# A change to a kernel

A Trainium2 kernel in Tile for eight cores. Each change is traced through the code before it is run; then its result is given, and at the end why.

## The inputs

From the reference program:

~~~python
D_MODEL = 2048
BATCH = 1
SEQ = 512
DEPTH = 1
CHUNK = 64
Q_BLOCK = 128
SB_HEADS = 8
SB_HEAD_DIM = 128
SB_WIDTH = SB_HEADS * SB_HEAD_DIM
SGU_GROUPS = 8
SGU_GROUP_DIM = 128
SGU_WIDTH = SGU_GROUPS * SGU_GROUP_DIM
SGU_LEN = 128
D_FF = 4 * D_MODEL
IN_COLS = 3 * SB_WIDTH + 2 * SGU_WIDTH + 2 * D_MODEL
EPS = 1e-6
kernel_name = "hybrid_stickbreak_sgu_block"
_drawn_inputs = setup_float32
def setup_float32(seed: int = 0) -> dict:
    key = jax.random.key(0)
    ks = jax.random.split(key, 16)
    f32 = jnp.float32
    nrm = lambda k, shape, s: jax.random.normal(k, shape, f32) * s
    return {
        "x": nrm(ks[0], (BATCH, SEQ, D_MODEL), 1.0),
        "g_mix": 1.0 + nrm(ks[1], (DEPTH, D_MODEL), 0.05),
        "w_in": nrm(ks[2], (DEPTH, D_MODEL, IN_COLS), D_MODEL ** -0.5),
        "g_q": 1.0 + nrm(ks[3], (DEPTH, SB_HEADS, SB_HEAD_DIM), 0.05),
        "g_k": 1.0 + nrm(ks[4], (DEPTH, SB_HEADS, SB_HEAD_DIM), 0.05),
        "sgu_ln_g": 1.0 + nrm(ks[5], (DEPTH, SGU_WIDTH), 0.05),
        "sgu_ln_b": nrm(ks[6], (DEPTH, SGU_WIDTH), 0.02),
        "w_spatial": nrm(ks[7], (DEPTH, SGU_GROUPS, SGU_LEN, SGU_LEN), SGU_LEN ** -0.5),
        "b_spatial": 1.0 + nrm(ks[8], (DEPTH, SGU_GROUPS, SGU_LEN), 0.05),
        "w_oa": nrm(ks[9], (DEPTH, SB_WIDTH, D_MODEL), SB_WIDTH ** -0.5),
        "w_ob": nrm(ks[10], (DEPTH, SGU_WIDTH, D_MODEL), SGU_WIDTH ** -0.5),
        "w_out": nrm(ks[11], (DEPTH, D_MODEL, D_MODEL), D_MODEL ** -0.5),
        "g_ff": 1.0 + nrm(ks[12], (DEPTH, D_MODEL), 0.05),
        "w_ff1": nrm(ks[13], (DEPTH, D_MODEL, D_FF), D_MODEL ** -0.5),
        "w_ff2": nrm(ks[14], (DEPTH, D_FF, D_MODEL), D_FF ** -0.5),
    }
def setup_float32(seed=0):
    import zlib
    import numpy as np
    out = dict(_drawn_inputs(seed))
    spreads = {}
    factors = {'g_q': 7.947, 'g_k': 7.617, 'sgu_ln_g': 3.799, 'sgu_ln_b': 8.0, 'b_spatial': 3.626}
    for name, (base, spread) in spreads.items():
        noise = np.random.default_rng([zlib.crc32(name.encode()), seed]).standard_normal(out[name].shape)
        drawn = base * np.exp(spread * noise) if base else spread * noise
        out[name] = __import__('jax').numpy.asarray(drawn.astype(out[name].dtype))
    for name, factor in factors.items():
        out[name] = (out[name] * factor).astype(out[name].dtype)
    return out
def setup_inputs():
    return {k: jnp.asarray(v).astype(jnp.bfloat16) for k, v in setup_float32(0).items()}
~~~

## The kernel

This version passes the check below.

~~~python
import concourse.bass as bass
from concourse import mybir
BF = mybir.dt.bfloat16
F32 = mybir.dt.float32
ALU = mybir.AluOpType
ACT = mybir.ActivationFunctionType
CORES = ("core_a", "core_b", "hbm")
GROUPS = [list(range(8))]
EPS = 1e-6
NEG = -30000.0
def input_shard_spec():
    return {
        "x": (None, None, CORES),
        "g_mix": (None, CORES),
        "g_q": (None, CORES, None),
        "g_k": (None, CORES, None),
        "sgu_ln_g": (None, CORES),
        "sgu_ln_b": (None, CORES),
        "w_spatial": (None, CORES, None, None),
        "b_spatial": (None, CORES, None),
        "w_oa": (None, None, CORES),
        "w_ob": (None, None, CORES),
        "w_out": (None, None, CORES),
        "g_ff": (None, CORES),
        "w_ff1": (None, None, CORES),
        "w_ff2": (None, None, CORES),
    }
def kernel(tc, ins, outs):
    nc = tc.nc
    PE, V, S, G, SP = nc.tensor, nc.vector, nc.scalar, nc.gpsimd, nc.sync
    out = outs[0]
    x = ins["x"]
    ET = mybir.EngineType
    DEP = mybir.DependencyInfo(mybir.DependencyClass.Sync, mybir.DependencyReason.DATA)
    with (
        tc.sbuf_pool(name="const", bufs=1) as cp,
        tc.sbuf_pool(name="acts", bufs=1) as ap_,
        tc.sbuf_pool(name="tmp", bufs=4) as tp,
        tc.psum_pool(name="mm", bufs=4) as mmp,
        tc.psum_pool(name="zz", bufs=2) as zzp,
        tc.psum_pool(name="sm", bufs=2) as smp,
        tc.manual_schedule(engines={ET.PE, ET.Activation, ET.DVE, ET.SP}),
    ):
        last = {}
        T = {}
        waiting = []
        def defer(n, fn):
            waiting.append([n, fn])
        def MM(*a, **k):
            last["pe"] = PE.matmul(*a, **k)
            for w in waiting:
                w[0] -= 1
            while waiting and waiting[0][0] <= 0:
                waiting.pop(0)[1]()
        def TR(*a):
            last["pe"] = PE.transpose(*a)
        def mm(dt=F32, shape=None):
            return mmp.tile(shape or [128, 512], dt, name="mm", tag="mm")
        def sm(shape, dt=F32):
            return smp.tile(shape, dt, name="sm", tag="sm")
        def A(i, shape, name):
            return ap_.tile(shape, BF, name=name, tag=f"A{i}")
        xo = ap_.tile([128, 4, 256], BF, name="xo")
        xr = x[0].rearrange("(t p) c -> p t c", p=128)
        S.dma_start(out=xo[:, 0:1], in_=xr[:, 0:1])
        S.dma_start(out=xo[:, 1:4], in_=xr[:, 1:4])
        pid = SP.partition_id()
        w_in = ins["w_in"]
        sp_loads = []
        def load_win(tile, c0, col, n, halves=(0, 1)):
            for kh in halves:
                d = SP.dma_start(
                    out=tile[:, kh * 8:(kh + 1) * 8, c0:c0 + n],
                    in_=w_in[0, kh * 1024:(kh + 1) * 1024, bass.ds(pid * n + col, n)].rearrange("(k p) c -> p k c", p=128),
                )
                sp_loads.append(d)
        pc = cp.tile([128, 2], BF, name="pc")
        S.dma_start(out=pc[:], in_=ins["g_mix"][0, :].rearrange("(k p) -> p k", p=128))
        S.preload_act_table_set("gelu_and_others")
        cols = cp.tile([128, 6], BF, name="cols")
        zer = cp.tile([128, 512], BF, name="zer")
        onesf = cp.tile([128, 128], F32, name="onesf")
        V.memset(onesf[:], 1.0)
        V.memset(zer[:], 0.0)
        identf = cp.tile([128, 128], F32, name="identf")
        G.affine_select(out=identf[:], in_=onesf[:], compare_op=ALU.is_equal, fill=0.0, base=0, pattern=[[-1, 128]], channel_multiplier=1)
        ident = cp.tile([128, 128], BF, name="ident")
        id_op = V.tensor_copy(ident[:], identf[:])
        mhalf = cp.tile([128, 4], F32, name="mhalf")
        V.memset(mhalf[:], -0.5)
        w_ga = A(4, [128, 16, 256], "w_ga")
        w_vv = A(5, [128, 16, 256], "w_vv")
        w_qk = A(6, [128, 16, 256], "w_qk")
        w_gb = A(7, [128, 16, 256], "w_gb")
        w_u = ap_.tile([128, 16, 128], BF, name="w_u", tag="G0")
        def load_ga(k0, k1):
            return SP.dma_start(
                out=w_ga[:, k0:k1, :],
                in_=w_in[0, k0 * 128:k1 * 128, bass.ds(pid * 256 + 5120, 256)].rearrange("(k p) c -> p k c", p=128),
            )
        load_ga(0, 8)
        load_ga(8, 14)
        def load_rest():
            first = len(sp_loads)
            load_win(w_qk, 0, 0, 128)
            load_win(w_qk, 128, 1024, 128)
            for kh in range(2):
                load_win(w_vv, 0, 2048, 128, (kh,))
                load_win(w_vv, 128, 4096, 128, (kh,))
            load_win(w_u, 0, 3072, 128)
            load_win(w_gb, 0, 7168, 256)
            tc.add_manual_dep(sp_loads[first].ins, last["pe"].ins.name, DEP, reason="the x exchange goes first")
        wsp = cp.tile([128, 128], BF, name="wsp")
        rows = cp.tile([128, 128], BF, name="rows")
        def load_small(after, pairs):
            for d_, s_ in pairs:
                d = S.dma_start(out=d_, in_=s_)
                tc.add_manual_dep(d.ins, after.ins.name, DEP, reason="the x exchange goes first")
        spatial_loads = (
            (wsp[:], ins["w_spatial"][0, 0, :, :]),
            (rows[:], ins["b_spatial"][0, 0, :].partition_broadcast(128)),
        )
        col_loads = (
            (cols[:, 0:1], ins["g_q"][0, :, :].rearrange("o p -> p o")),
            (cols[:, 1:2], ins["g_k"][0, :, :].rearrange("o p -> p o")),
            (cols[:, 2:3], ins["sgu_ln_g"][:, :].rearrange("o p -> p o")),
            (cols[:, 3:5], ins["g_ff"][0, :].rearrange("(k p) -> p k", p=128)),
            (cols[:, 5:6], ins["sgu_ln_b"][:, :].rearrange("o p -> p o")),
        )
        w_ab = ap_.tile([128, 2, 8, 256], BF, name="w_ab", tag="w_ab")
        w_ob, w_oa = w_ab[:, 0], w_ab[:, 1]
        w1 = [ap_.tile([128, 16, 256], BF, name=f"w1_{i}") for i in range(4)]
        w2 = [ap_.tile([128, 8, 2, 256], BF, name="w2_0")]
        queue = []
        def later(dst, src):
            queue.append((dst, src))
        def halves(tile, src, n):
            r = src.rearrange("(k p) c -> p k c", p=128)
            for kh in range(2):
                later(tile[:, kh * n:(kh + 1) * n, :], r[:, kh * n:(kh + 1) * n, :])
        halves(w_ob, ins["w_ob"][0], 4)
        halves(w_oa, ins["w_oa"][0], 4)
        def later_wo():
            T["w_o"] = ap_.tile([128, 16, 256], BF, name="w_o", tag="w_o")
            r_ = ins["w_out"][0].rearrange("(k p) c -> p k c", p=128)
            for kh in (1, 0):
                queue.insert(4, (T["w_o"][:, kh * 8:(kh + 1) * 8, :], r_[:, kh * 8:(kh + 1) * 8, :]))
        for i in range(4):
            halves(w1[i], ins["w_ff1"][0, :, i * 256:(i + 1) * 256], 8)
        def later_w2(i):
            for j in range(2):
                later(w2[i][:, :, j, :], ins["w_ff2"][0].rearrange("(r f j p) c -> p f j r c", r=8, f=4, j=2, p=128)[:, i, j])
        def pace(n=1):
            for _ in range(n):
                if queue:
                    dst, src = queue.pop(0)
                    d = SP.dma_start(out=dst, in_=src)
                    tc.add_manual_dep(d.ins, last["pe"].ins.name, DEP, reason="pace the weight loads")
        pc2 = cp.tile([128, 8], F32, name="pc2")
        gq = cp.tile([128, 1], F32, name="gq")
        trif = cp.tile([128, 128], F32, name="trif")
        tri = cp.tile([128, 128], BF, name="tri")
        mask = cp.tile([128, 384], BF, name="mask")
        nones = cp.tile([128, 128], BF, name="nones")
        epsc = cp.tile([128, 1], F32, name="epsc")
        nident = cp.tile([128, 128], BF, name="nident")
        onesm = cp.tile([128, 128], BF, name="onesm")
        gk, lng, gff, nlnb = pc2[:, 1:2], pc2[:, 2:3], pc2[:, 3:5], pc2[:, 6:7]
        G.affine_select(out=trif[:], in_=onesf[:], compare_op=ALU.is_ge, fill=0.0, base=0, pattern=[[-1, 128]], channel_multiplier=1)
        def warmup(warm, n):
            for _ in range(n):
                PE.matmul(warm[:], zer[:, 0:128], zer[:], start=True, stop=True)
        def more_consts():
            V.tensor_scalar(tri[:], trif[:], -1.0, None, ALU.mult)
            V.memset(mask[:, 128:256], 1.0)
            for c0 in (0, 256):
                V.tensor_scalar(mask[:, c0:c0 + 128], trif[:], -1.0, 1.0, ALU.mult, ALU.add)
            V.memset(epsc[:], EPS)
            V.memset(onesm[:], 1.0 / 128.0)
        cur = {}
        def open_group(outs_, n):
            cur["cm"] = tc.collective(replica_groups=GROUPS, shared_outs=outs_, sems=n)
            cur["cc"] = cur["cm"].__enter__()
            cur["i"] = 0
        def close_group():
            cur["cm"].__exit__(None, None, None)
        def allgather(dst, src, how="R p f -> S p R f"):
            cc, i = cur["cc"], cur["i"]
            cur["i"] += 1
            cc.remote_dma_broadcast_einops(dst, src, remote_sem=cc.sems[i], repeat=how)
            cc.wait_inc(cc.sems[i], 16, acquire=[dst])
        xT = [A(2, [128, 2, 8, 256], "xT0"), A(3, [128, 2, 8, 264], "xT1")]
        x_snd = ap_.tile([128, 1032], BF, name="x_snd", tag="xsnd")
        ssq = cp.tile([128, 4], F32, name="ssq")
        ssq_all = xT[1][:, 1, :, 256:264]
        r = cp.tile([128, 4], F32, name="r")
        rT = cp.tile([128, 512], F32, name="rT")
        def xk(h, k):
            return xT[h][:, :, k // 2, (k % 2) * 128:(k % 2) * 128 + 128]
        def xkt(tb, k):
            return xT[tb // 2][:, tb % 2, k // 2, (k % 2) * 128:(k % 2) * 128 + 128]
        def prep(tb):
            pt = mm(BF, [128, 2, 128])
            for m in range(2):
                TR(pt[:, m, :], xo[:, tb, m * 128:(m + 1) * 128], ident[:])
            d = V.tensor_tensor(x_snd[:, tb * 256:tb * 256 + 256].rearrange("p (m t) -> p m t", m=2), pt[:], pc[:].unsqueeze(2).to_broadcast([128, 2, 128]), ALU.mult)
            jk = tp.tile([128, 256], BF, name="jk0", tag="jk", bufs=2)
            S.activation(jk[:], xo[:, tb, :], ACT.Square, accum_out=ssq[:, tb:tb + 1])
            n = 256
            if tb == 3:
                n = 264
                V.tensor_copy(x_snd[:, 1024:1028], ssq[:])
                V.tensor_tensor(x_snd[:, 1028:1032], ssq[:], x_snd[:, 1024:1028], ALU.subtract)
            if tb < 2:
                for e in range(2):
                    allgather(xT[0][:, tb].rearrange("p r (m t) -> p r m t", m=2)[:, :, :, e * 64:e * 64 + 64],
                              x_snd[:, tb * 256:tb * 256 + 256].rearrange("p (m t) -> p m t", m=2)[:, :, e * 64:e * 64 + 64], "R p m t -> S p R m t")
            else:
                allgather(xT[1][:, tb - 2, :, 0:n], x_snd[:, tb * 256:tb * 256 + n])
            return d
        def stat():
            V.tensor_reduce(r[:], ssq_all.rearrange("p r (e t) -> p t r e", e=2), mybir.AxisListType.XY, ALU.add)
            V.tensor_scalar(r[:], r[:], 1.0 / 2048.0, EPS, ALU.mult, ALU.add)
            G.tensor_tensor(r[:], r[:], mhalf[:], ALU.pow)
        rd = [cp.tile([128, 2, 128], BF, name=f"rd{h}") for h in range(2)]
        def rdiag(h):
            for b in range(2):
                rc = r[:, 2 * h + b:2 * h + b + 1]
                V.tensor_scalar(rd[h][:, b], nident[:], rc, None, ALU.mult)
        def rbc(h):
            ps = sm([128, 256])
            MM(ps[:], nones[:], rd[h][:].rearrange("p a b -> p (a b)"), start=True, stop=True)
            V.tensor_copy(rT[:, hs(h)], ps[:])
        def hs(h):
            return slice(h * 256, h * 256 + 256)
        def rTb(h):
            return rT[:, hs(h)].unsqueeze(1).to_broadcast([128, 2, 256])
        def proj(ps, w, h, m):
            for k in range(16):
                MM(ps, w[:, k, m * 128:(m + 1) * 128], xk(h, k), start=(k == 0), stop=(k == 15))
        tga = ap_.tile([128, 2, 2, 256], F32, name="tga")
        tgb = ap_.tile([128, 2, 2, 256], F32, name="tgb")
        def gate_evac(ps, tg, h):
            V.tensor_tensor(tg[:, h], ps[:], rTb(h), ALU.mult)
        def gate_tanh(tg, h):
            S.activation(tg[:, h], tg[:, h], ACT.Tanh, scale=0.5)
        v_sb = ap_.tile([128, 4, 128], BF, name="v_sb")
        vg = ap_.tile([128, 4, 128], F32, name="vg")
        st = cp.tile([128, 4, 2], F32, name="st")
        def vv(tb):
            ps = mm(F32, [128, 256])
            for k in range(16):
                MM(ps[:], xkt(tb, k), w_vv[:, k, :], start=(k == 0), stop=(k == 15))
            S.mul(vg[:, tb, :], ps[:, 128:256], r[:, tb:tb + 1])
            V.tensor_scalar(v_sb[:, tb, :], ps[:, 0:128], r[:, tb:tb + 1], None, ALU.mult)
        def vgelu():
            for tb in range(4):
                S.activation(vg[:, tb, :], vg[:, tb, :], ACT.Gelu, accum_out=st[:, tb, 0:1])
                jk = tp.tile([128, 128], F32, name="jk", tag="jk", bufs=2)
                V.scalar_tensor_tensor(jk[:], vg[:, tb, :], 1.0, vg[:, tb, :], ALU.mult, ALU.mult, accum_out=st[:, tb, 1:2])
        st_all = cp.tile([128, 8, 8], F32, name="st_all")
        tot = cp.tile([128, 8], F32, name="tot")
        mom = cp.tile([128, 4], F32, name="mom")
        rstd = cp.tile([128, 4], F32, name="rstd")
        vn = ap_.tile([128, 4, 128], BF, name="vn")
        def ln_exchange():
            allgather(st_all[:], st[:].rearrange("p a b -> p (a b)"))
        def ln_stats():
            V.tensor_reduce(tot[:], st_all[:].rearrange("p r a -> p a r"), mybir.AxisListType.X, ALU.add)
            V.scalar_tensor_tensor(rstd[:], tot[:, 0:8:2], 1.0 / 1048576.0, tot[:, 0:8:2], ALU.mult, ALU.mult)
            V.scalar_tensor_tensor(rstd[:], tot[:, 1:8:2], 1.0 / 1024.0, rstd[:], ALU.mult, ALU.subtract)
            V.tensor_scalar(rstd[:], rstd[:], 0.0, EPS, ALU.max, ALU.add)
            G.tensor_tensor(rstd[:], rstd[:], mhalf[:], ALU.pow)
            V.tensor_scalar(mom[:], tot[:, 0:8:2], 1.0 / 1024.0, None, ALU.mult)
        def ln_apply():
            for tb in range(4):
                V.tensor_scalar(vn[:, tb, :], vg[:, tb, :], mom[:, tb:tb + 1], rstd[:, tb:tb + 1], ALU.subtract, ALU.mult)
        wT = cp.tile([128, 128], BF, name="wT")
        bias2 = cp.tile([128, 128], F32, name="bias2")
        def spatial_consts():
            V.tensor_copy(pc2[:, 0:6], cols[:])
            V.tensor_scalar(gq[:], pc2[:, 0:1], 128.0 ** -0.5, None, ALU.mult)
            V.tensor_scalar(nlnb, pc2[:, 5:6], -1.0, None, ALU.mult)
        def spatial_consts1():
            ps = sm([128, 128], BF)
            TR(ps[:], wsp[:], ident[:])
            V.tensor_copy(wT[:], ps[:])
            V.memset(wT[64:128, 0:64], 0.0)
        def spatial_consts2():
            ps = sm([128, 128])
            MM(ps[:], nones[:], wT[:], start=True, stop=True)
            V.scalar_tensor_tensor(bias2[:], ps[:], nlnb, rows[:], ALU.mult, ALU.add)
        qn = ap_.tile([128, 512], BF, name="qn")
        kn = ap_.tile([128, 512], BF, name="kn")
        qs = [None, None]
        sq = [None, None]
        facs = [None, None]
        def qk_evac(h, ps):
            qs[h] = tp.tile([128, 2, 256], F32, name="qs", tag="f2")
            V.tensor_tensor(qs[h][:], ps[:], rTb(h), ALU.mult)
            sq[h] = tp.tile([128, 512], BF, name="sq", tag="b1", bufs=6)
            S.activation(sq[h][:], qs[h][:].rearrange("p a b -> p (a b)"), ACT.Square)
        def qk_norm(h):
            ms = sm([128, 512])
            MM(ms[:], onesm[:], sq[h][:], start=True, stop=True)
            fac = facs[h] = tp.tile([128, 2, 256], F32, name="fac", tag="f2")
            facf = fac[:].rearrange("p a b -> p (a b)")
            S.activation(facf, ms[:], ACT.Ln, bias=epsc[:, 0:1])
            S.activation(facf, facf, ACT.Exp, scale=-0.5)
        def qk_scale(h):
            fac = facs[h]
            V.scalar_tensor_tensor(qn[:, hs(h)], qs[h][:, 0, :], gq[:, 0:1], fac[:, 0, :], ALU.mult, ALU.mult)
            V.scalar_tensor_tensor(kn[:, hs(h)], qs[h][:, 1, :], gk, fac[:, 1, :], ALU.mult, ALU.mult)
        ug = ap_.tile([128, 512], F32, name="ug")
        def uproj(h):
            ps = mm(F32, [128, 256])
            proj(ps[:], w_u, h, 0)
            V.tensor_tensor(ug[:, hs(h)], ps[:], rT[:, hs(h)], ALU.mult)
        def ugelu():
            S.activation(ug[:], ug[:], ACT.Gelu)
        o_snd = ap_.tile([128, 2, 256], BF, name="o_snd")
        s_snd = ap_.tile([128, 512], BF, name="s_snd")
        def sgu(b):
            h, e = b // 2, b % 2
            if e == 0:
                T["sg"] = sm([128, 2, 128])
            ps = T["sg"]
            MM(ps[:, e, :], vn[:, b, :], wT[:], start=True, stop=True)
            if e == 1:
                t1 = tp.tile([128, 2, 128], F32, name="t1", tag="f1", bufs=2)
                V.scalar_tensor_tensor(t1[:], ps[:], lng, bias2[:].unsqueeze(1).to_broadcast([128, 2, 128]), ALU.mult, ALU.add)
                V.tensor_tensor(s_snd[:, hs(h)], t1[:].rearrange("p a b -> p (a b)"), ug[:, hs(h)], ALU.mult)
                allgather(T["s_all"][:, h], s_snd[:, hs(h)])
        class Att:
            def __init__(self, h):
                self.h, self.nb = h, 2 * h + 2
                self.width = [512] * h + [384]
                self.hi, self.at, self.z, self.m, self.sp = [], [], [], [], []
                self.cols = []
                for sb in range(self.nb):
                    t0 = 128 if sb == self.nb - 1 else 0
                    self.cols.append((sb // 2, (sb % 2) * 256, 256 - t0, t0))
            def scores(self, p):
                h = self.h
                if h == 0:
                    zt = mm()
                else:
                    zt = zzp.tile([128, 512], F32, name="zz", tag="zz")
                self.z.append(zt)
                for sb in (2 * p, 2 * p + 1):
                    _, c0, n, t0 = self.cols[sb]
                    first = sb % 2 == 0
                    MM(zt[:, c0:c0 + n], kn[:, sb * 128:(sb + 1) * 128], qn[:, h * 256 + t0:h * 256 + 256], start=first, stop=True, skip_group_check=True)
            def soft_a(self, p):
                w, z = self.width[p], self.z[p]
                m = tp.tile([128, 512], F32, name="att_m", tag="f2")
                V.tensor_scalar(m[:, 0:w], z[:, 0:w], 30.0, None, ALU.min)
                S.activation(m[:, 0:w], m[:, 0:w], ACT.Exp)
                S.activation(m[:, 0:w], m[:, 0:w], ACT.Ln, bias=1.0)
                self.m.append(m)
            def soft_b(self, p):
                w, z, m = self.width[p], self.z[p], self.m[p]
                sp = tp.tile([128, 512], F32, name="att_sp", tag="f2")
                V.tensor_tensor(sp[:, 0:w], m[:, 0:w], z[:, 0:w], ALU.max)
                a = tp.tile([128, 512], BF, name="att_hi", tag="b1", bufs=6)
                if p == self.h:
                    V.tensor_tensor(a[:, 0:w], sp[:, 0:w], mask[:], ALU.mult)
                else:
                    V.tensor_copy(a[:, 0:w], sp[:, 0:w])
                self.hi.append(a)
                self.sp.append(sp)
            def soft_c(self, p):
                w = self.width[p]
                G.tensor_tensor(self.m[p][:, 0:w], self.sp[p][:, 0:w], self.hi[p][:, 0:w], ALU.subtract)
                if p == self.h:
                    d = self.m[p][:].rearrange("p (b c) -> p b c", b=2)[:, :, 0:128]
                    G.affine_select(out=d, in_=d, compare_op=ALU.is_ge, fill=-NEG, base=-1, pattern=[[0, 2], [1, 128]], channel_multiplier=-1)
            def sums(self):
                a = self.sm = tp.tile([128, 512], BF, name="att_sm", tag="b1", bufs=6)
                lo, hi = self.hi
                V.tensor_copy(a[:, 0:128], hi[:, 0:128])
                V.tensor_tensor(a[:, 128:256], hi[:, 128:256], hi[:, 256:384], ALU.add)
                V.tensor_tensor(a[:, 256:512], a[:, 0:256], lo[:, 256:512], ALU.add)
            def tails(self):
                nb, cols = self.nb, self.cols
                for sb in range(nb - 1, -1, -1):
                    p, c0, n, t0 = cols[sb]
                    zt = self.z[p]
                    MM(zt[:, c0:c0 + n], tri[:], self.hi[p][:, c0:c0 + n], start=False, stop=sb == nb - 1, skip_group_check=True)
                    if sb < nb - 2:
                        o_ = 256 * (nb - 3 - sb)
                        MM(zt[:, c0:c0 + n], nones[:], self.sm[:, o_:o_ + 256], start=False, stop=True, skip_group_check=True)
                    for s2 in range(sb + 1, nb) if sb >= nb - 2 else ():
                        p2, c2, n2, t2 = cols[s2]
                        d = t2 - t0
                        MM(zt[:, c0 + d:c0 + d + n2], nones[:], self.hi[p2][:, c2:c2 + n2], start=False, stop=s2 == nb - 1, skip_group_check=True)
                    if sb % 2 == 0:
                        w = self.width[p]
                        a = tp.tile([128, 512], BF, name="att_a", tag="at", bufs=2)
                        m = self.m[p]
                        V.tensor_tensor(m[:, 0:w], zt[:, 0:w], m[:, 0:w], ALU.subtract)
                        S.activation(a[:, 0:w], m[:, 0:w], ACT.Exp)
                        self.at.insert(0, a)
            def values(self):
                h = self.h
                po = sm([128, 256])
                for sb, (p, c0, n, t0) in enumerate(self.cols):
                    MM(po[:, t0:256], v_sb[:, sb, :], self.at[p][:, c0:c0 + n], start=(sb == 0), stop=(sb == self.nb - 1))
                V.tensor_copy(o_snd[:, h, :], po[:])
                allgather(T["o_all"][:, h], o_snd[:, h, :])
        m_snd = ap_.tile([128, 2, 2, 256], BF, name="m_snd")
        m_all = [None, None]
        def merge_a(h):
            pa = mm(F32, [128, 2, 256])
            for m in range(2):
                for k in range(8):
                    MM(pa[:, m, :], w_oa[:, k, m * 128:(m + 1) * 128], T["o_all"][:, h, k, :], start=(k == 0), stop=(k == 7))
            V.scalar_tensor_tensor(tga[:, h], tga[:, h], 1.0, pa[:], ALU.add, ALU.mult)
        def merge_b(h):
            for m in range(2):
                pb = mm(F32, [128, 256])
                for k in range(8):
                    MM(pb[:], w_ob[:, k, m * 128:(m + 1) * 128], T["s_all"][:, h, k, :], start=(k == 0), stop=(k == 7))
                tb_ = tp.tile([128, 256], F32, name="mb", tag="f1", bufs=2)
                V.scalar_tensor_tensor(tb_[:], tgb[:, h, m, :], 1.0, pb[:], ALU.add, ALU.mult)
                V.tensor_tensor(m_snd[:, h, m, :], tb_[:], tga[:, h, m, :], ALU.add)
                allgather(m_all[h][:, m], m_snd[:, h, m, :])
        xn = ap_.tile([128, 4, 256], BF, name="xn")
        g_all = [None, None]
        sx = cp.tile([128, 4], F32, name="sx")
        sx_all = cp.tile([128, 8, 4], F32, name="sx_all")
        rr2 = cp.tile([128, 4], F32, name="rr2")
        def wout(h):
            def send(b):
                tb = 2 * h + b
                pt = sm([128, 2, 128], BF)
                for m in range(2):
                    TR(pt[:, m, :], xn[:, tb, m * 128:(m + 1) * 128], ident[:])
                V.tensor_tensor(T["g_snd"][:, tb], pt[:], gff.unsqueeze(2).to_broadcast([128, 2, 128]), ALU.mult)
                allgather(g_all[h][:, b], T["g_snd"][:, tb].rearrange("p a b -> p (a b)"))
                if tb == 3:
                    allgather(sx_all[:], sx[:])
                    close_group()
            for b in range(2):
                tb = 2 * h + b
                ps = mm(F32, [128, 256])
                n = 0
                for m in range(2):
                    for rk in range(8):
                        MM(ps[:], m_all[h][:, m, rk, b * 128:(b + 1) * 128], T["w_o"][:, rk * 2 + m, :], start=(n == 0), stop=(n == 15))
                        n += 1
                V.scalar_tensor_tensor(xn[:, tb, :], ps[:], 0.5, xo[:, tb, :], ALU.mult, ALU.add)
                jk = tp.tile([128, 256], BF, name="jk2", tag="jk", bufs=2)
                S.activation(jk[:], xn[:, tb, :], ACT.Square, accum_out=sx[:, tb:tb + 1])
                defer(8, lambda b=b: send(b))
        def ff_scale():
            V.tensor_reduce(rr2[:], sx_all[:].rearrange("p r t -> p t r"), mybir.AxisListType.X, ALU.add)
            V.tensor_scalar(rr2[:], rr2[:], 1.0 / 2048.0, EPS, ALU.mult, ALU.add)
            V.reciprocal(rr2[:], rr2[:])
        act_tag = [[2, 3, 4, 5], [6, 7, 0, 1]]
        act_all = [None, None]
        def ff1(h):
            for fp in range(4):
                ps = mm(F32, [128, 2, 2, 128])
                for j in range(2):
                    for k in range(16):
                        MM(ps[:, j], w1[fp][:, k, j * 128:(j + 1) * 128],
                           g_all[h][:, :, k // 2, (k % 2) * 128:(k % 2) * 128 + 128], start=(k == 0), stop=(k == 15))
                if h == 0 and fp == 0:
                    for hh in range(2):
                        act_all[hh] = [A(act_tag[hh][f], [128, 8, 512], f"act{hh}{f}") for f in range(4)]
                    open_group([a[:] for hh in range(2) for a in act_all[hh]], 8)
                a = tp.tile([128, 512], BF, name="ft", tag="ft", bufs=3)
                pf = ps[:].rearrange("p a b c -> p (a b c)")
                rl = tp.tile([128, 512], F32, name="rl", tag="f2")
                S.activation(rl[:], pf, ACT.Relu)
                V.tensor_tensor(a[:], rl[:], pf, ALU.mult)
                allgather(act_all[h][fp][:], a[:])
                yield fp
        y_snd = ap_.tile([128, 4, 256], BF, name="y_snd")
        def ff2(tb):
            h, b = tb // 2, tb % 2
            if tb == 0:
                for hh in range(2):
                    full[hh] = ap_.tile([128, 2, 2048], BF, name=f"full{hh}", tag=("G0", "o_all")[hh])
                open_group([f[:] for f in full], 7)
            f = full[h][:, b, :].rearrange("p (r c) -> p r c", r=8)
            o = out[0, tb * 128:(tb + 1) * 128, :].rearrange("p (r c) -> p r c", r=8)
            for c0, c1 in (((0, 256),) if tb < 3 else ((0, 64), (64, 128), (128, 208), (208, 256))):
                ps = mm(F32, [128, c1 - c0])
                n = 0
                for fp in range(4):
                    for rk in range(8):
                        for j in range(2):
                            MM(ps[:], act_all[h][fp][:, rk, j * 256 + b * 128:j * 256 + b * 128 + 128], w2[fp][:, rk, j, c0:c1], start=(n == 0), stop=(n == 63))
                            n += 1
                V.scalar_tensor_tensor(y_snd[:, tb, c0:c1], ps[:], rr2[:, tb:tb + 1], xn[:, tb, c0:c1], ALU.mult, ALU.add)
                allgather(f[:, :, c0:c1], y_snd[:, tb, c0:c1])
                for r0, r1 in ((0, 8),) if c1 < 256 or 0 < tb < 3 else ((0, 4), (4, 8)):
                    SP.dma_start(out=o[:, r0:r1, c0:c1], in_=f[:, r0:r1, c0:c1])
        full = [None, None]
        T["o_all"] = ap_.tile([128, 2, 8, 256], BF, name="o_all", tag="o_all")
        T["s_all"] = ap_.tile([128, 2, 8, 256], BF, name="s_all", tag="s_all")
        open_group([xT[0][:], xT[1][:]], 6)
        warm = zzp.tile([128, 512], F32, name="warm", tag="zz")
        warmup(warm, 4)
        evs = [prep(tb) for tb in range(4)]
        close_group()
        d = load_ga(14, 16)
        tc.add_manual_dep(d.ins, evs[0].ins.name, DEP, reason="the first x exchange goes first")
        warmup(warm, 8)
        V.memset(nones[:], -1.0)
        V.tensor_scalar(nident[:], identf[:], -1.0, None, ALU.mult)
        more_consts()
        stat()
        rdiag(0)
        rdiag(1)
        pg = [mm(F32, [128, 2, 256]) for _ in range(2)]
        steps = [(tb, e * 64, 64, 0, 14) for tb in range(2) for e in range(2)]
        steps += [(0, 0, 128, 14, 16), (1, 0, 128, 14, 16), (2, 0, 128, 0, 16), (3, 0, 128, 0, 16)]
        for i, (tb, t0, n, k0, k1) in enumerate(steps):
            for m in range(2):
                for k in range(k0, k1):
                    c0 = (tb % 2) * 128 + t0
                    MM(pg[m][:, tb // 2, c0:c0 + n], w_ga[:, k, m * 128:(m + 1) * 128], xkt(tb, k)[:, t0:t0 + n],
                       start=(i == 0 and k == 0), stop=(k == 15), skip_group_check=True)
                    if i == 0 and m == 0 and k == 0:
                        load_small(last["pe"], spatial_loads + col_loads)
                        load_rest()
        def evac():
            rbc(0)
            rbc(1)
            for m in range(2):
                V.tensor_tensor(tga[:, :, m, :], pg[m][:], rT[:].rearrange("p (h t) -> p h t", h=2), ALU.mult)
                S.activation(tga[:, :, m, :], tga[:, :, m, :], ACT.Tanh, scale=0.5)
        ps = mm(F32, [128, 2, 256])
        ps2 = mm(F32, [128, 2, 256])
        defer(4, evac)
        proj(ps[:, 0, :], w_qk, 0, 0)
        proj(ps2[:, 0, :], w_qk, 1, 0)
        S.preload_act_table_set("natural_log_exp_and_others")
        for h in range(2):
            m_all[h] = A(h, [128, 2, 8, 256], f"m_all{h}")
        open_group([T["o_all"][:], T["s_all"][:], st_all[:], m_all[0][:], m_all[1][:]], 9)
        defer(10, spatial_consts1)
        proj(ps[:, 1, :], w_qk, 0, 1)
        qk_evac(0, ps)
        defer(13, lambda: qk_norm(0))
        spatial_consts()
        spatial_consts2()
        later_wo()
        proj(ps2[:, 1, :], w_qk, 1, 1)
        pace(4)
        qk_evac(1, ps2)
        qk_scale(0)
        att = [Att(0), Att(1)]
        defer(12, lambda: qk_norm(1))
        vv(0)
        pace(2)
        qk_scale(1)
        att[0].scores(0)
        att[0].soft_a(0)
        att[0].soft_b(0)
        vv(1)
        pace(2)
        att[1].scores(0)
        att[1].soft_a(0)
        att[0].soft_c(0)
        att[1].scores(1)
        att[1].soft_a(1)
        att[1].soft_b(0)
        def mid():
            att[0].tails()
            att[1].soft_b(1)
            att[1].sums()
            att[1].soft_c(1)
            att[1].soft_c(0)
        defer(22, mid)
        vv(2)
        pace(1)
        defer(43, att[0].values)
        vv(3)
        defer(31, att[1].tails)
        S.preload_act_table_set("gelu_and_others")
        vgelu()
        ln_exchange()
        S.preload_act_table_set("natural_log_exp_and_others")
        uproj(0)
        uproj(1)
        S.preload_act_table_set("gelu_and_others")
        ugelu()
        ln_stats()
        defer(25, att[1].values)
        ps = mm(F32, [128, 2, 256])
        pace(1)
        proj(ps[:, 0, :], w_gb, 0, 0)
        pace(1)
        ln_apply()
        proj(ps[:, 1, :], w_gb, 0, 1)
        gate_evac(ps, tgb, 0)
        gate_tanh(tgb, 0)
        ps = mm(F32, [128, 2, 256])
        for b in range(4):
            defer(8 + 2 * b, lambda b=b: sgu(b))
        proj(ps[:, 0, :], w_gb, 1, 0)
        proj(ps[:, 1, :], w_gb, 1, 1)
        gate_evac(ps, tgb, 1)
        gate_tanh(tgb, 1)
        pace(1)
        merge_a(0)
        merge_b(0)
        merge_a(1)
        pace(1)
        for h in range(2):
            g_all[h] = ap_.tile([128, 2, 8, 256], BF, name=f"g_all{h}", tag=("G0", "o_all")[h])
        merge_b(1)
        close_group()
        open_group([g_all[0][:], g_all[1][:], sx_all[:]], 5)
        T["g_snd"] = ap_.tile([128, 4, 2, 128], BF, name="g_snd", tag="xsnd")
        wout(0)
        wout(1)
        w2.append(ap_.tile([128, 8, 2, 256], BF, name="w2_1", tag="w_ab"))
        w2.append(ap_.tile([128, 8, 2, 256], BF, name="w2_2", tag="s_all"))
        w2.append(ap_.tile([128, 8, 2, 256], BF, name="w2_3", tag="w_o"))
        for i in range(4):
            later_w2(i)
        for h in range(2):
            for fp in ff1(h):
                if h == 0:
                    pace(3 if fp == 0 else 2)
        close_group()
        assert not queue, len(queue)
        ff_scale()
        for tb in range(4):
            ff2(tb)
        close_group()
~~~

## The check

Each version is built for the chip and then run in the instruction-level simulator with its race detector on. The run must end, and the outputs must be finite and agree with the reference within bounds. A version can fail by a data race, a semaphore race, a deadlock, NaN or inf, wrong values, a read of memory that it has not written, or a refusal by the build. The simulator fills memory that was never written with NaN and refuses most reads of bytes that still belong to an earlier tile. Tile gives a tile its slot at its first write; tiles of one tag take their slots in the order in which the code first writes them, while other ready work may be reordered; a deadlock over slots is found when the kernel is built.

## Change 1, to the kernel above

~~~diff
--- before.py
+++ after.py
@@ -104,18 +104,20 @@
             first = len(sp_loads)
             load_win(w_qk, 0, 0, 128)
             load_win(w_qk, 128, 1024, 128)
-            for kh in range(2):
-                load_win(w_vv, 0, 2048, 128, (kh,))
-                load_win(w_vv, 128, 4096, 128, (kh,))
+            load_win(w_vv, 0, 2048, 128, (0,))
+            load_win(w_vv, 128, 4096, 128, (0,))
+            load_win(w_vv, 0, 2048, 128, (1,))
+            small_loads(col_loads[:2])
+            load_win(w_vv, 128, 4096, 128, (1,))
             load_win(w_u, 0, 3072, 128)
+            small_loads(spatial_loads + col_loads[2:])
             load_win(w_gb, 0, 7168, 256)
             tc.add_manual_dep(sp_loads[first].ins, last["pe"].ins.name, DEP, reason="the x exchange goes first")
         wsp = cp.tile([128, 128], BF, name="wsp")
         rows = cp.tile([128, 128], BF, name="rows")
-        def load_small(after, pairs):
+        def small_loads(pairs):
             for d_, s_ in pairs:
-                d = S.dma_start(out=d_, in_=s_)
-                tc.add_manual_dep(d.ins, after.ins.name, DEP, reason="the x exchange goes first")
+                SP.dma_start(out=d_, in_=s_)
         spatial_loads = (
             (wsp[:], ins["w_spatial"][0, 0, :, :]),
             (rows[:], ins["b_spatial"][0, 0, :].partition_broadcast(128)),
@@ -278,8 +280,7 @@
         wT = cp.tile([128, 128], BF, name="wT")
         bias2 = cp.tile([128, 128], F32, name="bias2")
         def spatial_consts():
-            V.tensor_copy(pc2[:, 0:6], cols[:])
-            V.tensor_scalar(gq[:], pc2[:, 0:1], 128.0 ** -0.5, None, ALU.mult)
+            V.tensor_copy(pc2[:, 2:6], cols[:, 2:6])
             V.tensor_scalar(nlnb, pc2[:, 5:6], -1.0, None, ALU.mult)
         def spatial_consts1():
             ps = sm([128, 128], BF)
@@ -525,7 +526,6 @@
                     MM(pg[m][:, tb // 2, c0:c0 + n], w_ga[:, k, m * 128:(m + 1) * 128], xkt(tb, k)[:, t0:t0 + n],
                        start=(i == 0 and k == 0), stop=(k == 15), skip_group_check=True)
                     if i == 0 and m == 0 and k == 0:
-                        load_small(last["pe"], spatial_loads + col_loads)
                         load_rest()
         def evac():
             rbc(0)
@@ -542,16 +542,15 @@
         for h in range(2):
             m_all[h] = A(h, [128, 2, 8, 256], f"m_all{h}")
         open_group([T["o_all"][:], T["s_all"][:], st_all[:], m_all[0][:], m_all[1][:]], 9)
-        defer(10, spatial_consts1)
         proj(ps[:, 1, :], w_qk, 0, 1)
         qk_evac(0, ps)
         defer(13, lambda: qk_norm(0))
-        spatial_consts()
-        spatial_consts2()
         later_wo()
         proj(ps2[:, 1, :], w_qk, 1, 1)
         pace(4)
         qk_evac(1, ps2)
+        V.tensor_copy(pc2[:, 0:2], cols[:, 0:2])
+        V.tensor_scalar(gq[:], pc2[:, 0:1], 128.0 ** -0.5, None, ALU.mult)
         qk_scale(0)
         att = [Att(0), Att(1)]
         defer(12, lambda: qk_norm(1))
@@ -585,7 +584,10 @@
         vgelu()
         ln_exchange()
         S.preload_act_table_set("natural_log_exp_and_others")
+        spatial_consts()
+        spatial_consts1()
         uproj(0)
+        spatial_consts2()
         uproj(1)
         S.preload_act_table_set("gelu_and_others")
         ugelu()
~~~

### Trace

1. The diff, hunk by hunk.
 - `load_rest`: the w_vv loop is unrolled into four `load_win` calls. `small_loads(col_loads[:2])` goes before the fourth, and `small_loads(spatial_loads + col_loads[2:])` goes between w_u and w_gb. Touches the SP queue, `cols`, `wsp`, `rows`.
 - `load_small(after, pairs)` on S becomes `small_loads(pairs)` on SP, without a manual dependency.
 - `spatial_consts`: copies only `pc2[:, 2:6]`; the `gq` line leaves.
 - The `load_small` call in the gate loop goes.
 - `defer(10, spatial_consts1)`, `spatial_consts()` and `spatial_consts2()` leave the q/k part. `pc2[:, 0:2]` and `gq` are written after `qk_evac(1, ps2)`.
 - `spatial_consts()` and `spatial_consts1()` now stand before `uproj(0)`, and `spatial_consts2()` between the two uprojs. Touches the "sm" tag (2 slots), `wT`, `bias2`, and the `waiting` counts.

2. Names and w_vv coverage. `load_rest` refers to `small_loads`, `col_loads` and `spatial_loads`, all bound later in the text than its `def`. It is called only in the gate loop, `if i == 0 and m == 0 and k == 0`, after all three are bound. `load_small` has no remaining caller. The four w_vv calls are (0,2048,kh0), (128,4096,kh0), (0,2048,kh1), (128,4096,kh1): the same four regions in the same order as the loop, so each byte of w_vv is written once.

3. Small loads and their missing dependency. Is anything but pacing lost? The destinations `cols`, `wsp` and `rows` are single-use "const" tiles with no earlier occupant and no earlier reader, and the sources are inputs. The removed edge only held the transfers behind a matmul. `add_manual_dep(sp_loads[first].ins, ...)` still uses index `first`, the first w_qk load, because `first` is taken just before that load is appended to `sp_loads`. SP is among the manually scheduled engines, so these issue after that wait. They are plain bf16 to bf16 copies, which the Trainium skill (DMA: Bandwidth & Descriptors) assigns to SP or ACT equally, so no cast or transpose rule is met.

4. Coverage of `cols`. `col_loads[:2]` writes columns 0 and 1; `col_loads[2:]` writes 2, 3:5 and 5:6. All six are traced before any read. The reads are now `cols[:, 0:2]` and `cols[:, 2:6]`, each exactly over its loads. Could the first read race with loads into 2:6 still in flight? The columns are disjoint bytes and the Vector instruction only reads them. Completion order between DMAs is not assumed either: Tile makes each reader wait on the semaphores of the DMAs that wrote its region.

5. Coverage of `pc2`. Readers:
 - `gq[:]` from column 0, and `gk = pc2[:, 1:2]` in `qk_scale`. Both writes stand immediately before `qk_scale(0)`.
 - `nlnb` (column 6) is written from column 5 in `spatial_consts`, and read by `spatial_consts2` afterwards.
 - `lng` (column 2) is read in `sgu`, deferred after the w_gb projections begin.
 - `gff` (3:5) is read in `wout`'s `send`, much later.
 No reader precedes its writer. The VectorE page warns that a same-engine read of a fresh scalar operand needs a semaphore; Tile traces those read-after-write pairs and emits the waits, including the new `pc2[:, 0:2]` to `gq` pair.

6. The `waiting` list around q/k. `evac` (4) pops on the fourth MM of `proj(ps[:, 0, :], ...)`; its two `rbc` MMs find an empty list. After `qk_evac(0, ps)`, `defer(13, qk_norm(0))` is queued. Formerly `spatial_consts2` consumed one count, so the norm fired on MM 12 of `proj(ps2[:, 1, :], w_qk, 1, 1)`; now on MM 13 of 16. `facs[0]` is still set before `qk_scale(0)`. The "f2" order stays qs0, fac0, qs1, fac1. `defer(12, qk_norm(1))` fires inside `vv(0)`, before `qk_scale(1)`.

7. The list around the uprojs. `mid` (22) stands at 6 after `vv(2)`. `values(0)` is queued at 43. MM 6 of `vv(3)` takes values to 37 and fires `mid`, whose `att[0].tails` issues three MMs: 34. Ten more MMs: 24. Then `tails` of att[1] is queued at 31.
 `spatial_consts1` uses `TR`, which does not count. `uproj(0)`: values 8, tails 15. `spatial_consts2` has one MM: 7 and 14. In `uproj(1)`, MM 7 fires `values(0)` with tails at 7; its two MMs leave 5; MM 12 fires `att[1].tails`. Formerly these were MM 8 and MM 13. Does either fire too early? `values(0)` needs `at` from `mid` and v_sb blocks 0 and 1, both traced earlier. `att[1].tails` needs `sums` and `hi` from `mid`, likewise. Nothing fires before what it uses, and `defer(25, att[1].values)` still comes after tails.

8. The "sm" slots. New order: rbc 0 (slot 0), rbc 1 (1), qk_norm 0 (0), qk_norm 1 (1), spatial_consts1 (0), spatial_consts2 (1), values(0) (0), values(1) (1), sgu. Does a wait close a ring?
 - The first norm's slot is freed by rbc 0's Vector copy, earlier on that queue; likewise the second's by rbc 1's.
 - The transpose waits for `S.activation(facf, ms[:], ACT.Ln, ...)` of head block 0, issued on ACT long before.
 - `spatial_consts2` waits for the second norm's Ln, issued during `vv(0)`.
 - `values(0)` waits for `V.tensor_copy(wT[:], ps[:])`, which precedes its own evacuation on DVE.
 Every release stands earlier in its queue than anything depending on the new tile.

9. Engine order near the new block. DVE: vgelu's sums, `pc2[:, 2:6]`, nlnb, wT copy, wT memset, ug half 0, bias2, then values(0)'s copy inside `uproj(1)`. PE: transpose of wsp, 16 MMs, the wT matmul, 16 MMs with the deferred ones among them. The wT matmul needs the wT copy and memset, which need the transpose and the cols loads. The ug evacuation before bias2 needs `uproj(0)`, earlier on PE, and `rT`, written earlier on DVE. The SP loads involved stand before all `pace` loads and before w_gb, so SP cannot be waiting for this DVE work when it reaches them. No cycle appears.

10. PSUM banks and later readers. The transpose and the wT matmul each own an "sm" bank, separate from the uproj "mm" bank. Each is one `start=True` write in a bank of its own, so another group's written-bits are untouched. `bias2` and `wT` are read in `sgu`, deferred behind the second w_gb projection, well after both writes. `rows` and `wsp` are read only in the moved functions. Operand kinds are unchanged: one PSUM input in the bias2 instruction, a bf16 transpose output, fp32 scalars.

11. Weighing. The queue of weights keeps its length, since the `pace` calls are unchanged and `later_wo` inserts at the same index. The arithmetic is the same with constants merely later. The riskiest new access is the `spatial_consts2` matmul reading wT so late while sharing "sm" with the deferred `values(0)`; it is closed by the DVE order of `V.tensor_copy(wT[:], ps[:])` ahead of that evacuation, and by MM 7 of `uproj(1)` being where values first fires. The forecast is a pass, with the residual risk in builder behaviour of the SP queue that the printed lines do not show.

Verdict before the run: it passes the check (chance of passing: 93 in 100).

### Result

The version passed the check.

## Why change 1 passed

A near version read memory that it had not written, or went out of bounds:

~~~text
concourse.bass_interp.WorkerFailure: Worker process crashed during simulation: 1 (exit code 1), 2 (exit code 1), 3 (exit code 1), 4 (exit code 1), 5 (exit code 1), 6 (exit code 1), 7 (exit code 1), 8 (exit code 1)
Worker 1 raised RuntimeError: Attempt to read data for sbuf tensor wT_176 (id: 54) accessed memory that's uninitialized
(The other workers' errors are in this exception's `raised`, and on stderr.)
~~~

From that version to this one:

~~~diff
--- before.py
+++ after.py
@@ -586,5 +586,5 @@
         S.preload_act_table_set("natural_log_exp_and_others")
         spatial_consts()
-        defer(2, spatial_consts1)
+        spatial_consts1()
         uproj(0)
         spatial_consts2()
~~~

The riskiest move is the late pair: `spatial_consts1()` writes `wT`, and `spatial_consts2()` reads it through `MM(ps[:], nones[:], wT[:], start=True, stop=True)`. The plain call before `uproj(0)` writes `wT` first in the traced order.

The near version queued it with `defer(2, spatial_consts1)`. In the kernel, every `MM` lowers all counts, but `while waiting and waiting[0][0] <= 0:` pops only from the head. Two entries stood ahead there: `att[0].values` at 24 and `att[1].tails` at 31.

After the 16 matmuls of `uproj(0)` they stand at 8 and 15. The deferred call stands at 2 - 16 = -14, overdue but blocked behind the head. `spatial_consts2()` then takes `wT` as its matmul operand before anything has written it. The near run's message says this: `sbuf tensor wT_176` "accessed memory that's uninitialized". By the same count, the deferred call could have run only after both heads popped, inside `uproj(1)`.

In this version the transpose, `V.tensor_copy(wT[:], ps[:])` and the memset are all traced before the read, so Tile sees a write to wait on. The constants' loads also precede their readers: columns 0 and 1 for `gq` and `gk`, the rest for `spatial_consts`.

On a chip. No chip run of this version is shown, and a pass in the simulator leaves that open.

The trace in hindsight. The forecast was right. Step 9 decided it: it sets the transpose, the `wT` copy and the memset before the `wT` matmul. Step 7's counts hold on recount: `att[0].values` and `att[1].tails` reach 8 and 15 after `uproj(0)`, then 7 and 14, and they fire on matmuls 7 and 12 of `uproj(1)`.

Step 10 says of the transpose and the matmul "Each is one `start=True` write"; the printed `PE.transpose(*a)` passes no such flag. By the Trainium skill's PSUM page, a transpose of 2-byte elements clears the bank's bits and overwrites whatever its flag; since it owns an "sm" bank, the step's conclusion stands.

The result settles the SP-queue doubt of step 11 for the simulator.

To carry over. When a producer is moved among callbacks held in a list that pops only its head, check which entries stand ahead of it: a short count does not make it run before a consumer that is called directly.
